# A change to a kernel

A Trainium2 kernel in raw Bass. Each change is traced through the code before it is run; then its result is given, and at the end why.

## The inputs

From the reference program:

~~~python
D_MODEL = 1024
BATCH = 1
SEQ = 512
DEPTH = 2
GRID_W = 64
CTX_LEN = 256
HEAD_DIM = 64
MIX_HALF = D_MODEL // 2
N_MOD = 9
D_FF = ((8 * D_MODEL // 3 + 127) // 128) * 128
EPS = 1e-6
ROPE_THETA = 10000.0
NEG = -1e30
N_EVEN = (DEPTH + 1) // 2
N_ODD = DEPTH // 2
A_HEADS = MIX_HALF // HEAD_DIM
A_KV_HEADS = A_HEADS // 4
WINDOW = 128
A_BLOCK = 128
A_W = A_HEADS * HEAD_DIM
A_KV = A_KV_HEADS * HEAD_DIM
B_GROUPS = MIX_HALF // HEAD_DIM
B_CHUNK = 128
B_W = B_GROUPS * HEAD_DIM
EVEN_SPLIT = [A_W, A_W + A_KV, A_W + 2 * A_KV, A_W + 2 * A_KV + B_W]
EVEN_IN = A_W + 2 * A_KV + 2 * B_W
EVEN_MIX = A_W + B_W
POOL_WINDOWS = (2, 4, 8, 16)
C_GROUPS = len(POOL_WINDOWS)
C_W = MIX_HALF
C_GROUP_W = C_W // C_GROUPS
D_HEADS = MIX_HALF // HEAD_DIM
D_W = D_HEADS * HEAD_DIM
NA_ROWS = 8
NA_COLS = 16
ODD_SPLIT = [C_W, C_W + D_W, C_W + 2 * D_W]
ODD_IN = C_W + 3 * D_W
ODD_MIX = C_W + D_W
DEPTH_2 = 1
HEAD_DIM_2 = 128
DN_HEADS = D_MODEL // 256
CONV_WIDTH = 4
CHUNK = 64
def setup_inputs(seed=0):
    out = dict(first_inputs(seed))
    for name, value in second_inputs(seed + 1).items():
        if name != "x":
            out[name + "_2"] = value
    return out
def setup_inputs(seed=0):
    import zlib
    import numpy as np
    out = dict(_drawn_inputs(seed))
    spreads = {}
    factors = {'ctx': 2.836,
     'a_q_gain': 8.0,
     'a_k_gain': 8.0,
     'a_sink': 8.0,
     'b_v_gain': 7.67,
     'b_bias': 3.44,
     'c_scale': 2.851,
     'd_q_gain': 8.0,
     'd_k_gain': 8.0,
     'd_rpb': 8.0,
     'norm_w_2': 5.685,
     'dn_dt_bias_2': 8.0,
     'dn_norm_w_2': 8.0,
     'q_norm_w_2': 8.0,
     'k_norm_w_2': 8.0}
    for name, (base, spread) in spreads.items():
        noise = np.random.default_rng([zlib.crc32(name.encode()), seed]).standard_normal(out[name].shape)
        drawn = base * np.exp(spread * noise) if base else spread * noise
        out[name] = jnp.asarray(drawn.astype(out[name].dtype))
    for name, factor in factors.items():
        out[name] = (out[name] * factor).astype(out[name].dtype)
    return out
~~~

## The kernel

This version passes the check below. Parts that the changes do not touch are left out, as marked.

~~~python
import concourse.bass as bass
from concourse import mybir
import numpy as np
from contextlib import ExitStack
P = 128
D = 1024
KD = D // P
TX, TC = 512, 256
T = TX + TC
TZ = T + 2
ZROW = T + 64
SHIFT = T
DFF = 2816
NJ = DFF // P
PARTS = ((0, 8), (8, 7), (15, 7))
EPS = 1e-6
NEG = -1e30
# ... lines 18 to 26 stand in the diff
        self.sem, self.order = sem, list(order)
    def at(self, tile, name):
        return tile // 2 * len(self.order) + self.order.index((tile % 2, name)) + 1
HALF = T // 2
SEGS = {"full+": ((0, HALF, 512 - HALF), (HALF, TZ, 512)), "full": ((0, HALF, 512 - HALF), (HALF, T, 512)),
        "x+": ((TC, 512, TC), (512, TZ, 512)), "x": ((TC, T, 0),), "own_x": ((0, TX, 0),)}
PARTS_OF = {"full": ((0, 0, TX, TC), (1, TX, T, 0)), "x+": ((0, 0, TX, TC),), "x": ((0, 0, TX, 0),)}
class Stage:
    def __init__(self, name, tiles, chunks, mode):
        self.name, self.tiles, self.chunks, self.mode = name, tiles, chunks, mode
        self.segs = SEGS[mode]
        self.parts = PARTS_OF["x" if mode == "own_x" else "full" if mode == "full+" else mode]
        self.tokens = T if mode.startswith("full") else TX
        self.biased = mode.endswith("+")
        self.origin = 512 - HALF if mode.startswith("full") else 0
        self.n = []
# ... lines 43 to 50 stand in the diff
        for i, (_, pairs) in enumerate(PARTS):
            stages += [Stage(f"ffn{f}_up{i}", 2 * pairs, KD, "full+" if f < 3 else "x"),
                       Stage(f"ffn{f}_down{i}", KD, pairs, "full" if f < 3 else "own_x")]
        if f == 0:
            stages += [Stage("ev_in", 15, KD, "full+"), Stage("ev_out", 8, KD, "full")]
        if f == 2:
            stages += [Stage("od_in_x", 8, KD, "x+"), Stage("od_in_kv", 8, KD, "full+"),
                       Stage("od_out", 8, KD, "x")]
    stages += [Stage("dn_in", 12, KD, "x"), Stage("dn_z", 4, KD, "x")]
    stages += [Stage(f"swa{h}_in", 9, KD, "x") for h in range(4)]
    stages += [Stage("swa_z", 4, KD, "x"), Stage("gates", 16, KD, "x"),
# ... lines 62 to 68 stand in the diff
        stage.n.append(tile.n)
        tiles.append(tile)
# ... lines 71 to 93 stand in the diff
        def region(size):
            a = place["at"]
            place["at"] = a + (size + 63) // 64 * 64
            return a
        def sb(name, at, shape, dt=f32):
            return nc.alloc_sbuf_tensor_at(name, [P] + list(shape), dt, offset=at)
        def words(*shape):
            return 4 * int(np.prod(shape))
# ... lines 102 to 104 left out
        RAW_AT = region(words(NRAW, WMAX))
        WH_AT = region(words(NW, WMAX))
        WL_AT = region(words(NW, WMAX))
        R_SIZE = 24 * words(T)
        R_AT = region(R_SIZE)
# ... lines 110 to 115 left out
        raw = sb("raw", RAW_AT, [NRAW, WMAX])
        wh = sb("wh", WH_AT, [NW, WMAX], f32r)
        wl = sb("wl", WL_AT, [NW, WMAX], f32r)
# ... lines 119 to 125 left out
        mod = small("mod", [2, NMOD, KD, 2])
        amul = small("amul", [2, 3, KD, 2])
        ngain = small("ngain", [2, 3, KD])
# ... lines 129 to 131 left out
        adab = small("adab", [2, NMOD * KD])
# ... lines 133 to 141 left out
        psum = ctx.enter_context(nc.psum_tensor("psum", [P, 4096], f32))
        assert place["at"] <= nc.sbuf_usable_end, place["at"]
        AQ, AK, BV, DQ, DK, CS, NW2, DNW, QN, KN, SINK = 0, 1, 2, 6, 7, 8, 12, 20, 21, 24, 27
        NHID = max(n for _, n in PARTS)
# ... lines 146 to 151 stand in the diff
        e2 = R_AT + words(15, T)
        vdup = sb("vdup", e2, [6, 2, 2, 64])
        wst = sb("wst", e2 + words(6, 256), [8, P])
        bbias = sb("bbias", e2 + words(6, 256) + words(8, P), [4, P])
# ... lines 156 to 158 left out
        assert e3 + words(6, 512) <= R_AT + words(23, T)
        ev_s = sb("ev_s", R_AT + words(7, T), [3, 640])
        ev_pt = sb("ev_pt", R_AT + words(7, T) + words(3, 640), [2, 640])
        ev_mask = sb("ev_mask", R_AT + words(7, T) + words(5, 640), [640])
        ox = sb("ox", R_AT, [8, TX])
        okv = sb("okv", R_AT + words(8, TX), [8, T])
        o2 = R_AT + words(8, TX) + words(8, T)
# ... lines 166 to 170 left out
        assert o3 + words(3, T) <= R_AT + words(23, T)
# ... lines 172 to 175 left out
        assert 3 * PADP + 4 * P <= 3 * T
        DW = TX + 4
        dn = sb("dn", R_AT, [12, DW])
# ... lines 179 to 215 left out
        assert s3 + words(4, TX) <= R_AT + words(23, T)
# ... lines 217 to 221 left out
        outb = sb("outb", sw, [4, D])
        szt = sb("szt", s2 + words(12, P), [4, TX])
        made = {}
        def S(name):
            if name not in made:
                made[name] = ctx.enter_context(nc.semaphore(name))
            return made[name]
        raw_loaded = [S(f"raw_loaded{c}") for c in range(NRAW)]
        w_hi, w_lo, tile_done, drained = S("w_hi"), S("w_lo"), S("tile_done"), S("drained")
        silu_done, gate_scaled = S("silu_done"), S("gate_scaled")
        DR, SILU = {}, {}
        for i, tile in enumerate(PROD):
            tile.slot = i % 2
            if "_up" in tile.stage.name and tile.k % 2 == 0:
                SILU[tile.n] = len(SILU) + 1
            else:
                DR[tile.n] = len(DR) + 1
            if i >= 2:
                last = PROD[i - 2].n
                if last in DR:
# ... lines 242 to 255 stand in the diff
            at = TILES[n].slot * 1024 + TILES[n].stage.origin
            return psum[:, at + a:at + b]
        def zcol(a):
            at = TC + a * P if a < TX // P else a * P - TX
            return slice(at, at + P)
        def load_tiles(sp, src):
# ... lines 262 to 285 stand in the diff
                at = TILES[n].slot * 1024
                for j, (w, x) in enumerate(((wh, xh), (wh, xl), (wl, xh))):
# ... lines 288 to 294 stand in the diff
                pe.wait_ge(w_lo, n + 1)
                if TILES[n].free:
                    pe.wait_ge(*TILES[n].free)
            first = 0
            if ready:
                first = 2
                pair = stage.n[0:2]
                for q in range(stage.chunks):
                    ready(q)
                    for n in pair:
# ... lines 305 to 307 left out
                        if q == stage.chunks - 1:
                            last.then_inc(tile_done, 1)
                    if side:
# ... lines 311 to 318 stand in the diff
                        own_ready(q)
                    last = chunk(n, q)
                    if freed and k == stage.tiles - 1 and q < stage.chunks - 1:
                        last.then_inc(freed, 1)
                last.then_inc(tile_done, 1)
                if then:
# ... lines 325 to 339 stand in the diff
            def use(n, k):
                if norm is not None and k == 0:
                    norm_factors(dve, norm)
                dve.wait_ge(tile_done, done(n))
                for g, s, e, a in stage.parts:
                    to = TC if g == 0 else 0
                    ins = nc.vector.tensor_tensor(dst[:, k, lead + s:lead + e], acc(n, a, a + e - s),
                                                  rf[:, to:to + e - s], ALU.mult)
                if stage.biased:
                    link(dve, "dve", ins)
                    for g, s, e, a in stage.parts:
                        ins = nc.vector.tensor_scalar(dst[:, k, lead + s:lead + e], dst[:, k, lead + s:lead + e],
                                                      acc(n, SHIFT + g, SHIFT + g + 1), None, ALU.add)
                ins.then_inc(drained, 1)
# ... lines 354 to 356 left out
        def residual(dve, stage, gate, n, k):
            dve.wait_ge(tile_done, done(n))
            for g, s, e, a in stage.parts:
                x, col = acc(n, a, a + e - s), gate(k, g)
                if col is None:
                    last = nc.vector.tensor_tensor(h[:, k, s:e], x, h[:, k, s:e], ALU.add)
                else:
                    last = nc.vector.scalar_tensor_tensor(h[:, k, s:e], x, col, h[:, k, s:e],
                                                          ALU.mult, ALU.add)
            last.then_inc(drained, 1)
        def drain_residual(dve, stage, gate, norm=None, split=None):
            def use(n, k):
                residual(dve, stage, gate, n, k)
                if k >= 1:
                    if split:
                        operand_lo(dve, norm, k - 1, split)
                    if norm is not None:
# ... lines 374 to 377 left out
            if norm is not None:
                add_squares(dve, norm, KD - 1, stage.tokens)
        n_sq, n_add, n_sum, n_sd, n_r, n_t, n_zf, n_hi, n_z = [S(x) for x in
# ... lines 381 to 387 stand in the diff
        def norm_scale(k):
            if k == 6:
                return lambda c, g: cols[:, NW2 + c:NW2 + c + 1]
            layer, kind = NORM_SHIFT[k]
            return lambda c, g: amul[:, layer, kind // 3, c, g:g + 1]
# ... lines 393 to 398 left out
        def add_squares(dve, k, c, tokens):
# ... lines 400 to 403 left out
            else:
                dve.wait_ge(n_add, KD * k + c)
                nc.vector.tensor_tensor(s, s, scr[:, c % 2, 0:tokens], ALU.add).then_inc(n_add, 1)
        def shift_cols(k, c):
            layer, kind = NORM_SHIFT[k]
            return (slice(c, c + 4), mod[:, layer, kind, c:c + 4, :])
        def shifts_before(k, c):
            return 2 * k + c // 4 + 1
        def operand_hi(act, k, c):
            if c % 4 == 0 and k in NORM_SHIFT:
                act.wait_ge(mod_done, MOD_OF_NORM[k] + (2 if k == 0 and c else 0))
                to, m = shift_cols(k, c)
                nc.scalar.activation(zh[:, to, SHIFT:TZ], m, ACT.Copy).then_inc(shift_hi, 1)
# ... lines 417 to 429 left out
        def next_operand(act, k, stage):
            def use(n, c):
                act.wait_ge(drained, DR[n])
# ... lines 433 to 435 left out
        def squares_of(act, k, stage):
            def use(n, c):
                act.wait_ge(drained, DR[n])
# ... lines 439 to 450 left out
        def norm_roots(act, k):
            act.wait_ge(n_sum, k + 1)
            at = norm_first(k)
            nc.scalar.activation(rf[:, at:T], psum[:, NPS + at:NPS + T], ACT.Sqrt,
                                 bias=eps_c[:, 0:1], scale=1.0 / D).then_inc(n_sd, 1)
# ... lines 456 to 475 left out
        def norm_act(act, k, tokens, scale, bias):
            act.wait_ge(n_sum, k + 1)
            nc.scalar.activation(ncol[:, 0:tokens // P], psum[:, NSUM:NSUM + tokens // P], ACT.Sqrt,
                                 bias=eps_c[:, 0:1], scale=1.0 / D).then_inc(n_sd, 1)
            act.wait_ge(mod_done, MOD_OF_NORM[k])
            for c in range(KD):
# ... lines 482 to 485 left out
                nc.scalar.activation(zh[:, c, TC:T], scr[:, c % 2, 0:tokens], ACT.Copy).then_inc(n_hi, 1)
# ... lines 487 to 504 left out
        NORM_OF_FFN = [0, 2, 3, 5]
# ... lines 506 to 524 left out
        def ffn_act(act, f):
            k, layer, s = NORM_OF_FFN[f], f // 2, 2 * (f % 2)
            if f == 3:
                norm_act(act, k, TX, mulcol(layer, s), modcol(layer, 3 * s))
            for up, down, pairs in ffn_parts(f):
                def silu(n, j):
# ... lines 531 to 535 left out
                    if f == 3:
                        act.wait_ge(tile_done, done(n))
# ... lines 538 to 547 left out
        def ffn_dve(dve, f):
            k, layer, s = NORM_OF_FFN[f], f // 2, 2 * (f % 2)
# ... lines 550 to 552 left out
            for up, down, pairs in ffn_parts(f):
                def hidden(n, j):
                    jj, b = j // 2, j // 2 % 2
                    p, gate = scr[:, 2 + b, 0:tok], scr[:, b, 0:tok]
                    if f < 3:
                        if pairs == f * NJ and j == 0:
                            norm_factors(dve, k)
                        dve.wait_ge(tile_done, done(n))
                        to = p if j % 2 else gate
                        ins = nc.vector.tensor_tensor(to, acc(n, 0, T), rf[:, 0:T], ALU.mult)
# ... lines 563 to 567 left out
                        for g, _, _, a in up.parts:
                            part = slice(a, a + (TX, TC)[g])
                            ins = nc.vector.scalar_tensor_tensor(p[:, part], p[:, part],
                                                                 acc(n, SHIFT + g, SHIFT + g + 1), gate[:, part],
                                                                 ALU.add, ALU.mult)
                    else:
                        if j % 2 == 0:
                            return
                        dve.wait_ge(tile_done, done(n))
                        dve.wait_ge(silu_done, pairs + jj + 1)
                        ins = nc.vector.tensor_tensor(p, gate, acc(n, 0, tok), ALU.mult)
                    ins.then_inc(drained, 1)
                    dve.wait_ge(drained, DR[n])
# ... lines 581 to 585 left out
                dve.wait_ge(mod_done, 18 * layer + 2 * (3 * s + 2) + 2)
                last = down.name.endswith("2")
                drain_residual(dve, down, lambda c, g: mod[:, layer, 3 * s + 2, c, g:g + 1],
                               AFTER_FFN[f] if last else None, norm_scale(AFTER_FFN[f]) if last else None)
        def bc(ap, shape):
            return ap.unsqueeze(2).to_broadcast(shape)
# ... lines 592 to 594 left out
        def link(eng, name, ins):
            chain[name] = chain.get(name, 0) + 1
            ins.then_inc(S(name + "_chain"), 1)
            eng.wait_ge(S(name + "_chain"), chain[name])
        consts = S("consts_loaded")
        x_in = [S(f"x_loaded{a}") for a in range(6)]
        first_loads = [(csc, "csc"), (ident, "c_ident")]
        first_in = S("first_loaded")
        const_loads = [(ones, "c_ones"), (sel64, "c_sel64"), (sel128, "c_sel128"), (perm_a, "c_perm_a"),
                       (perm_b, "c_perm_b"), (eps_c, "c_eps"), (ngain, "ngain"),
                       (cols, "cols"), (adab, "adab")]
        ada_row, ada_tr, scc_hi, scc_lo, silu_c = [S(x) for x in
# ... lines 607 to 618 stand in the diff
            pe.wait_ge(w_lo, n + 1)
            if j % 4 == 0 and b >= 2:
                pe.wait_ge(ada_row, b - 1)
            at = ADA_ACC + b % 2 * 512
# ... lines 623 to 629 stand in the diff
            b = ada_block(j, 1)
            if b is not None:
                pe.wait_ge(ada_row, b + 1)
                if b >= 1:
                    pe.wait_ge(mod_done, b)
                for i in range(4):
                    m = MT + b % 4 * 16 + i * 4
                    last = nc.tensor.transpose(psum[:, m:m + 4], adarow[0:4, b % 2, i * P:(i + 1) * P],
                                               ident[0:4, 0:4])
                last.then_inc(ada_tr, 1)
        def ada_act(act, n):
            split_hi(act, n + AHEAD)
            b = ada_block(TILES[n].k, 0)
            if b is not None:
                act.wait_ge(tile_done, done(ADA.n[4 * b + 3]))
                if b >= 2:
                    act.wait_ge(ada_tr, b - 1)
                at = ADA_ACC + b % 2 * 512
                nc.scalar.activation(adarow[0:4, b % 2, :], psum[0:4, at:at + 512], ACT.Copy).then_inc(ada_row, 1)
        def ada_dve(dve, n):
            split_lo(dve, n + AHEAD)
            b = ada_block(TILES[n].k, 2)
            if b is not None:
                layer, col = ADA_ORDER[b]
                kind, c = col // 2, slice(4 * (col % 2), 4 * (col % 2) + 4)
                dve.wait_ge(ada_tr, b + 1)
                m = mod[:, layer, kind, c, :]
# ... lines 657 to 678 stand in the diff
        def start_pe(pe):
            def transpose_rows(a):
                pe.wait_ge(x_in[a], 16)
                if a >= 2:
# ... lines 683 to 689 left out
            for j in range(ADA_START):
                if X_AT <= j < X_AT + 6:
                    transpose_rows(j - X_AT)
                ada_pe(pe, ADA.n[j])
# ... lines 694 to 699 left out
        def start_act(act):
            act.wait_ge(first_in, 16 * len(first_loads))
            nc.scalar.activation(scc[:], csc[:], ACT.Silu).then_inc(silu_c, 1)
            act.wait_ge(silu_c, 1)
            nc.scalar.activation(scc4[:, :, 0:2], scc[:], ACT.Copy).then_inc(scc_hi, 1)
            for n in range(AHEAD):
                split_hi(act, n)
            for j in range(ADA_START):
                ada_act(act, ADA.n[j])
                a = j - X_AT - 1
                if 0 <= a < 6 and a % 2 == 0:
                    act.wait_ge(x_tr, a + 1)
                    nc.scalar.activation(*x_copy(a), ACT.Copy).then_inc(x_cp[0], 1)
# ... lines 713 to 716 left out
                    square(act, 0, j - SQ_AT, T)
                if Z_AT <= j < Z_AT + 4:
                    operand_hi(act, 0, j - Z_AT)
            for c in range(4, KD):
# ... lines 721 to 726 stand in the diff
            nc.vector.tensor_tensor(scc4[:, :, 2:4], scc[:], scc4[:, :, 0:2], ALU.subtract).then_inc(scc_lo, 1)
            for n in range(AHEAD):
                split_lo(dve, n)
            scale = norm_scale(0)
            for j in range(ADA_START):
                if j == 4:
                    wait_consts(dve)
                ada_dve(dve, ADA.n[j])
# ... lines 735 to 742 left out
            for c in range(ADA_START - Z_AT - 2, KD):
# ... lines 744 to 746 left out
        hn_sq, hn_mm, hn_sd, hn_r, hn_bc, hn_n, hn_rot, hn_tmp, hn_f = [S("head_" + x) for x in
            ("sq", "sum", "root", "r", "spread", "normed", "rotated", "rot_parts", "roped")]
# ... lines 749 to 831 left out
        def heads_act(act, name, squared=0):
# ... lines 833 to 837 left out
            if gr.heads == 2:
                act.wait_ge(hn_r, gr.number + 1)
                for i, it in enumerate(gr.items):
# ... lines 841 to 843 left out
                    nc.scalar.activation(gr.sq[:, it.k % 2, 0:it.tokens].rearrange("p (n d) -> p n d", n=n),
                                         gr.rr[:, 0, it.at:it.at + n].unsqueeze(2).to_broadcast([P, n, 64]),
                                         ACT.Copy).then_inc(hn_rep, 1)
# ... lines 847 to 854 left out
        def heads_dve(dve, name):
            gr = groups[name]
            items = gr.items
            def rope(it):
# ... lines 859 to 868 left out
                nc.vector.tensor_tensor(x, x, part, ALU.add).then_inc(hn_f, 1)
# ... lines 870 to 880 left out
        def after_heads(eng, name):
            it = groups[name].items[-1]
            eng.wait_ge(hn_n, it.k + 1)
            if it.r + (it.rope is not None):
                eng.wait_ge(hn_f, it.r + (it.rope is not None))
# ... lines 886 to 919 left out
        def add_units(name, us, lag=2):
# ... lines 921 to 925 left out
        def att_pe(pe, name):
            us = units[name]
            lag = us[0].lag
            for i in range(len(us) + lag + 1):
                if i < len(us):
                    u = us[i]
                    if i >= lag:
                        pe.wait_ge(at_s, u.u - lag + 1)
# ... lines 934 to 954 left out
        def att_act(act, name):
            us = units[name]
            lag = us[0].lag
            for i in range(len(us) + lag + 1):
                if lag <= i < len(us) + lag:
# ... lines 960 to 963 left out
                    nc.scalar.activation(u.pt[:, u.u % 2, 0:len(u.vals) * P],
                                         psum[:, u.pt0:u.pt0 + len(u.vals) * P], ACT.Copy).then_inc(at_pc, 1)
# ... lines 966 to 974 left out
                if i > lag and len(us[i - lag - 1].out) == 3:
                    u = us[i - lag - 1]
                    act.wait_ge(at_pv, u.u + 1)
                    nc.scalar.activation(u.out[1], u.output()[u.out[0]], ACT.Copy).then_inc(at_hi, 1)
        def att_dve(dve, name, hi_before):
            us = units[name]
            lag = us[0].lag
            def scale_scores(u):
                w, k = len(u.vals) * P, u.u % 4
                dve.wait_ge(at_qk, u.u + 1)
                if u.i > lag:
                    dve.wait_ge(at_t, u.u - lag)
                if u.before:
                    u.before(dve)
                for n, (c, cw, m) in enumerate(u.segs):
                    if m is None:
                        ins = nc.vector.tensor_scalar(u.probs(c, cw), u.scores(c, cw), u.scale, None, ALU.mult)
                    else:
                        ins = nc.vector.scalar_tensor_tensor(u.probs(c, cw), u.scores(c, cw), u.scale, m,
# ... lines 994 to 1002 left out
            def divide(u):
                w, k = len(u.vals) * P, u.u % 4
                dve.wait_ge(at_e, u.u + 1)
                if u.sink is not None:
                    link(dve, "dve", nc.vector.tensor_tensor(rsum[:, k:k + 1], rsum[:, k:k + 1],
                                                             esink[:, k:k + 1], ALU.add))
                link(dve, "dve", nc.vector.reciprocal(rinv[:, k:k + 1], rsum[:, k:k + 1]))
                nc.vector.tensor_scalar(u.probs(u.c0, w), u.probs(u.c0, w), rinv[:, k:k + 1], None,
                                        ALU.mult).then_inc(at_p, 1)
            for i in range(len(us) + lag + 1):
                if i < len(us):
                    scale_scores(us[i])
                if lag - 1 <= i < len(us) + lag - 1:
                    divide(us[i - lag + 1])
                if i > lag:
                    u = us[i - lag - 1]
# ... lines 1019 to 1025 left out
        ev_loaded, ev_mask_in = S("ev_loaded"), S("ev_mask_loaded")
        gelu_done, v_tr, v_cp = S("gelu_done"), S("v_transposed"), S("v_copied")
        vv_tr, vv_cp, mx_mm, mx_d, mx_hi, cat_lo = [S(x) for x in
            ("vv_transposed", "vv_copied", "mix_sum", "mix_done", "mix_hi", "mix_lo")]
        EI, EO = ST["ev_in"], ST["ev_out"]
        def even_pool(pool):
            pool.wait_ge(tile_done, done(EI.n[0] - 1))
            pool.dma_start(ropea[:], t["c_ropea"]).then_inc(ev_loaded, 16)
            pool.dma_start(wst[:], t["wst"]).then_inc(ev_loaded, 16)
# ... lines 1035 to 1040 stand in the diff
                r0 = hd % 2 * 64
                r = slice(r0, r0 + 64)
                g = hd // 4
                q, k = ev[r, hd // 2, :], ev[r, 4 + g, :]
# ... lines 1045 to 1047 left out
                for n in range(6):
                    s = slice(n * P, (n + 1) * P)
                    out = (r, zh[r, hd // 2, zcol(n)], zl[r, hd // 2, zcol(n)])
                    if n < 4:
# ... lines 1052 to 1054 left out
                        tiles = list(range(lo, n + 1)) + [4, 5]
                        if n < 3:
                            keys.append((q[:, s], k[:, (n + 1) * P:(n + 2) * P], 512, P))
                            tiles.append(n + 1)
                        w = len(tiles) * P
                        us.append(Unit(keys=keys, c0=c0, segs=[(c0, w, ev_mask[:, c0:c0 + w])],
                                            scale=0.125, vals=[val(x) for x in tiles], sink=sink,
# ... lines 1062 to 1069 left out
        def even_pe(pe):
            products(pe, EI, zh, zl, **beside_first(pe, 1))
            pe.wait_ge(drained, all_drained(EI))
# ... lines 1073 to 1101 left out
            products(pe, EO, zh, zl, freed=z_free)
        def even_act(act):
            act_tiles(act, EI, lambda n, k: norm_roots(act, 1) if k == 0 else None)
            act.wait_ge(drained, all_drained(EI))
# ... lines 1106 to 1113 left out
            for a in range(6):
                act.wait_ge(vv_tr, a + 1)
                nc.scalar.activation(vvt[:, a, :], psum[:, a % 2 * 512:a % 2 * 512 + 512], ACT.Copy)\
                    .then_inc(vv_cp, 1)
            for a in range(6):
                act.wait_ge(mx_d, a + 1)
                nc.scalar.activation(zh[:, 4:8, zcol(a)],
                                     scr[:, a % 2, 0:512].rearrange("p (m n) -> p m n", m=4), ACT.Copy)\
                    .then_inc(mx_hi, 1)
            att_act(act, "even")
            def squares_before(n, k):
# ... lines 1125 to 1130 stand in the diff
                    act.wait_ge(z_free, c + 1)
                else:
                    act.wait_ge(drained, DR[EO.n[c]])
                operand_hi(act, 2, c)
            square(act, 2, KD - 1, T)
        def even_dve(dve):
# ... lines 1137 to 1145 left out
            for a in range(6):
# ... lines 1147 to 1149 left out
                for g in range(2):
                    r = slice(64 * g, 64 * g + 64)
                    ins = nc.vector.tensor_tensor(b[r], mix[r, :, g, :], bbias[r], ALU.add)
                    link(dve, "dve", ins)
# ... lines 1154 to 1160 left out
            dve.wait_ge(mod_done, 12)
# ... lines 1162 to 1200 left out
        def odd_pool(pool):
            pool.wait_ge(n_sum, 5)
            pool.wait_ge(tile_done, done(OX.n[0] - 1))
# ... lines 1204 to 1209 left out
        def odd_pe(pe):
            products(pe, OX, zh, zl, **beside_first(pe, 4))
            products(pe, OKV, zh, zl)
            pe.wait_ge(drained, all_drained(OKV))
# ... lines 1214 to 1243 left out
        def odd_dve(dve):
            drain_to(dve, OX, ox, norm=4)
            dve.wait_ge(drained, all_drained(OX))
# ... lines 1247 to 1280 left out
            dve.wait_ge(mod_done, 30)
            drain_residual(dve, OO, lambda c, g: mod[:, 1, 5, c, g:g + 1], 5)
# ... lines 1283 to 1290 left out
        BETA, SPX, SPM, SPE, GG, EAL, NAB = 0, 1, 2, 3, 4, 5, 6
# ... lines 1292 to 1311 left out
        def dn_pool(pool):
            pool.wait_ge(tile_done, done(DI.n[0] - 1))
# ... lines 1314 to 1468 left out
        def dn_pair_dve(dve, pair):
# ... lines 1470 to 1472 left out
            def done(ins, name, a):
                ins.then_inc(dd.sem, 1)
                dve.wait_ge(dd.sem, dd.at(a, name))
# ... lines 1476 to 1479 left out
            for a in pair:
# ... lines 1481 to 1506 left out
                tt(buf["ke"][:], bank4(5), bc(dncol[:, sm + 1, 4:8], full), ALU.mult).then_inc(dd.sem, 1)
# ... lines 1508 to 1536 left out
        def dn_pe(pe):
# ... lines 1538 to 1551 left out
            pe.wait_ge(drained, all_drained(DZ))
# ... lines 1553 to 1569 left out
        def dn_act(act):
            def conv_silu(m):
                act.wait_ge(conv_d, m + 1)
                nc.scalar.activation(dn[:, m, 4:DW], cacc[:, m % 2, :], ACT.Silu).then_inc(conv_s, 1)
# ... lines 1574 to 1584 left out
            nc.scalar.activation(wbah[:], wba[:], ACT.Copy).then_inc(ba_w, 1)
# ... lines 1586 to 1590 left out
            act.wait_ge(drained, all_drained(DZ))
            nc.scalar.activation(dz[:], dz[:], ACT.Silu).then_inc(z_silu, 1)
# ... lines 1593 to 1607 left out
            nc.scalar.activation(odnh[:], dz[:], ACT.Copy).then_inc(dn_hi, 1)
        sp_s, sp_d = S("softplus_act"), S("softplus_dve")
        def dn_dve(dve):
            dve.wait_ge(tile_done, done(DI.n[0] - 1))
            link(dve, "dve", nc.vector.memset(dn[:, :, 0:4], 0.0))
            def conv(n, m):
                if m == 0:
                    dve.wait_ge(dn_loaded, 32)
                dve.wait_ge(drained, DR[n])
# ... lines 1617 to 1620 left out
                for j in range(1, 4):
                    ins = nc.vector.scalar_tensor_tensor(c, dn[:, m, 1 + j:1 + j + TX], wconv[:, m, j:j + 1], c,
# ... lines 1623 to 1625 left out
                ins.then_inc(conv_d, 1)
# ... lines 1627 to 1652 left out
            ins = nc.vector.tensor_tensor(row(GG), row(SPX), mid(dncol[:, EAL, 0:4], 4), ALU.mult)
            ins.then_inc(gates_d, 1)
# ... lines 1655 to 1669 left out
        def sw_units(hd):
            us = []
            for n in (1, 3, 2, 0):
# ... lines 1673 to 1676 left out
                for j, (g, a) in enumerate(blocks):
                    if j and j % 4 and blocks[j - 1][0] == g:
                        q, k, c, w = keys.pop()
                        first = blocks[j - w // P][1]
# ... lines 1681 to 1698 left out
        def swa_pe(pe):
            pe.wait_ge(dn_lo, 1)
            for hd in range(4):
# ... lines 1702 to 1709 left out
                pe.wait_ge(drained, all_drained(SW[hd]))
# ... lines 1711 to 1722 left out
        def swa_act(act):
            for hd in range(4):
                gr = groups[f"swa{hd}"]
                def squares(n, k):
                    if k < 6:
                        act.wait_ge(drained, DR[n])
# ... lines 1729 to 1732 left out
                for g in range(3):
                    act.wait_ge(svt_tr, 3 * hd + g + 1)
                    nc.scalar.activation(svt[:, g], psum[:, 2048 + g % 2 * 1024:2560 + g % 2 * 1024]
                                         .rearrange("p (a n) -> p a n", a=4), ACT.Copy).then_inc(svt_cp, 1)
# ... lines 1737 to 1755 left out
        def tail_pe(pe):
# ... lines 1757 to 1761 left out
            def transpose_chunk(c):
                pe.wait_ge(drained, DR[OU.n[c]])
# ... lines 1764 to 1778 left out
        def tail_act(act):
            def z_silu_of(n, k):
                act.wait_ge(drained, DR[n])
                nc.scalar.activation(szt[:, k], szt[:, k], ACT.Silu).then_inc(sz_silu, 1)
            act_tiles(act, SZ, z_silu_of)
            act.wait_ge(sz_m, 1)
            nc.scalar.activation(osh[:], oswa[:], ACT.Copy).then_inc(os_hi, 1)
            def sigmoid_of(n, k):
                act.wait_ge(drained, DR[n])
# ... lines 1788 to 1790 left out
            def upper(n, k):
                act.wait_ge(mg_d, k + 1)
                nc.scalar.activation(zh[:, k, TC:T], gt[:, k, :], ACT.Copy).then_inc(mg_hi, 1)
            act_tiles(act, BS, upper)
            def copy_rows(half):
                for a in range(4):
                    act.wait_ge(o_tr, 4 * half + a + 1)
                    nc.scalar.activation(outb[:, a, half * 512:half * 512 + 512],
                                         psum[:, a * 1024 + 512:a * 1024 + 1024], ACT.Copy).then_inc(o_cp, 1)
            act_tiles(act, OU, lambda n, k: copy_rows(0) if k == 5 else None)
            copy_rows(1)
        def tail_dve(dve):
# ... lines 1803 to 1810 left out
            def gate_dn(n, k):
                dve.wait_ge(tile_done, done(n))
                nc.vector.tensor_tensor(gt[:, k, :], acc(n, 0, TX), gt[:, k, :], ALU.mult).then_inc(drained, 1)
            dve_tiles(dve, BD, gate_dn)
            def gate_swa(n, k):
                dve.wait_ge(tile_done, done(n))
                nc.vector.tensor_tensor(gt[:, 8 + k, :], acc(n, 0, TX), gt[:, 8 + k, :], ALU.mult)\
                    .then_inc(drained, 1)
                dve.wait_ge(drained, DR[n])
                nc.vector.tensor_tensor(gt[:, k, :], gt[:, k, :], gt[:, 8 + k, :], ALU.add).then_inc(mg_d, 1)
# ... lines 1821 to 1825 left out
        def tail_sp(sp):
            for half in range(2):
                for a in range(4):
                    sp.wait_ge(o_cp, 4 * half + a + 1)
                    sp.dma_start(t["out"][a * P:(a + 1) * P, half * 512:half * 512 + 512],
                                 outb[:, a, half * 512:half * 512 + 512]).then_inc(o_st, 16)
            sp.wait_ge(o_st, 8 * 16)
        block = ctx.enter_context(nc.Block())
        @block.sync
        def _(sp):
# ... lines 1836 to 1842 stand in the diff
                    f, i = int(name[3]), int(name[-1])
                    return t["wup"][f][2 * PARTS[i][0] + k] if "_up" in name else t[f"wdn{i}"][f][k]
                if name.startswith("od_in"):
                    return t["od_in"][k + (8 if name == "od_in_kv" else 0)]
                if name.startswith("swa") and name.endswith("_in"):
                    return t["w2_sw"][int(name[3])][k]
                return sources[name][k]
            load_tiles(sp, source)
            tail_sp(sp)
# ... lines 1852 to 1894 left out
def shape_constants():
# ... lines 1896 to 1903 left out
        for first in heads:
# ... lines 1905 to 1914 left out
    row, col = (tok // 64).astype(f), (tok % 64).astype(f)
# ... lines 1916 to 1929 left out
    c["c_ev_mask"] = np.concatenate([neg(k >= q), z, z, z, neg(k <= q)], 1)
# ... lines 1931 to 1934 left out
    c["c_smask"] = np.stack(sm, 1)
    cnt = np.zeros((4, TX), f)
    for g, w in enumerate((2, 4, 8, 16)):
        lo, hi = np.clip(tok - w // 2, 0, TX), np.clip(tok + w - w // 2, 0, TX)
        cnt[g] = f(1) / (hi - lo).astype(f)
    c["c_pcnt"] = np.broadcast_to(cnt[None], (P, 4, TX)).copy()
# ... lines 1941 to 1945 left out
    c["c_dmask"] = np.stack(dm, 1).astype(f)
    return c
def tiles(w, chunks):
    k, n = w.shape
    return np.ascontiguousarray(w.reshape(chunks, P, n // P, P).transpose(2, 1, 0, 3).reshape(n // P, P, chunks * P))
def lay_out(inp):
    f = {k: np.asarray(v) for k, v in inp.items()}
    a = shape_constants()
# ... lines 1954 to 1961 stand in the diff
    up = np.stack([np.stack([tiles(g[:, :DFF], KD), tiles(g[:, DFF:], KD)], 1) for g in gu])
    a["wup"] = np.ascontiguousarray(up.reshape(4, 2 * NJ, P, D))
    for i, (at, pairs) in enumerate(PARTS):
        a[f"wdn{i}"] = np.stack([tiles(w[at * P:(at + pairs) * P], pairs) for w in wd])
    w = f["ev_w_in"][0]
    k0, k1 = w[:, 512:576], w[:, 576:640]
    a["ev_in"] = tiles(np.concatenate([w[:, :512], k0, k0, k1, k1, w[:, 640:]], 1), KD)
    a["ev_out"] = tiles(f["ev_w_out"][0], KD)
    a["wst"] = np.ascontiguousarray(f["b_ws"][0].transpose(2, 0, 1))
    a["bbias"] = np.ascontiguousarray(np.repeat(f["b_bias"][0].reshape(4, 2, P).transpose(1, 0, 2), 64, 0))
    a["od_in"] = tiles(f["od_w_in"][0], KD)
    a["od_out"] = tiles(f["od_w_out"][0], KD)
    a["wpool"] = np.ascontiguousarray(f["c_w_pool"][0].transpose(1, 0, 2))
# ... lines 1975 to 1980 left out
    a["nbias"] = np.ascontiguousarray(np.where(ok, nb, np.float32(NEG)).reshape(8, P, 1024))
    w2 = f["w_in_2"][0]
    a["w2_dn"] = tiles(w2[:, 0:1536], KD)
    a["w2_z"] = tiles(w2[:, 1536:2048], KD)
    a["wba"] = np.ascontiguousarray(w2[:, 2048:2056].reshape(KD, P, NBA).transpose(1, 0, 2))
    qkv = w2[:, 2056:2056 + 4608].reshape(D, 3, 3, 4, P)
    a["w2_sw"] = np.stack([tiles(qkv[:, :, :, hd].reshape(D, 9 * P), KD) for hd in range(4)])
    a["w2_sz"] = tiles(w2[:, 6664:7176], KD)
    a["w2_ga"] = tiles(w2[:, 7176:9224], KD)
    a["w2_bd"] = tiles(f["w_branch_dn_2"][0], 4)
    a["w2_bs"] = tiles(f["w_branch_swa_2"][0], 4)
    a["w2_out"] = tiles(f["w_out_2"][0], KD)
# ... lines 1993 to 2016 left out
~~~

## The check

Each version is built for the chip and then run in the instruction-level simulator with its race detector on. The run must end, and the outputs must be finite and agree with the reference within bounds. A version can fail by a data race, a semaphore race, a deadlock, NaN or inf, wrong values, a read of memory that it has not written, or a refusal by the build. The simulator fills memory that was never written with NaN and refuses most reads of bytes that still belong to an earlier tile. The race detector takes semaphore waits and drains, with what follows from them, as order. Queue order serves between TensorE's matmuls and transposes, except in the row-tile case below; on another engine it does not order a compute instruction's write after an earlier compute instruction's read, whatever the distance. It also counts as data races, when nothing orders them, two engines on one PSUM bank and 32-partition quadrant, reads included; two matmuls from different row tiles of one tiling mode into one bank and quadrant; and two Pool instructions in which different Q7 cores both read or both write the same 16 partitions, the cores being counted from each operand's start partition. A wait on an engine's compute instruction covers its earlier compute instructions. Most reads of SBUF or PSUM bytes last written under another tensor's name are refused, padding included.

## Change 1, to the kernel above

~~~diff
--- before.py
+++ after.py
@@ -18,9 +18,8 @@
 NMOD = 9
 WMAX = KD * P
 NRAW, NW, AHEAD = 4, 3, 2
-ADA_TILES = 144
 ADA_START = 16
-ADA_FFN = 64
+MODS = {"ffn0": 48, "ffn1": 40, "ffn2": 40}
 NBA = 8
 class Steps:
     def __init__(self, sem, order):
@@ -43,8 +42,8 @@
 class Tile:
     def __init__(self, n, stage, k):
         self.n, self.stage, self.k = n, stage, k
-        self.words = stage.chunks * P if stage.name != "ada" else 2 * 512
-        self.slot, self.free = None, None
+        self.words = {"ada": 2 * 512, "mod": D}.get(stage.name, stage.chunks * P)
+        self.slot, self.free, self.p = None, None, None
 def plan():
     stages = []
     for f in range(4):
@@ -62,7 +61,7 @@
                Stage("br_dn", 8, 4, "own_x"), Stage("br_swa", 8, 4, "own_x"), Stage("out", 8, KD, "x")]
     return stages
 def stream(stages):
-    ada = Stage("ada", ADA_TILES, 2, "own_x")
+    ada, mods = Stage("ada", ADA_START, 2, "own_x"), Stage("mod", sum(MODS.values()), KD, "own_x")
     tiles, left = [], 0
     def add(stage):
         tile = Tile(len(tiles), stage, len(stage.n))
@@ -71,23 +70,25 @@
     for _ in range(ADA_START):
         add(ada)
     for s in stages:
-        if s.name in ("ffn0_up0", "ffn1_up0"):
-            left = ADA_FFN
+        if s.name.endswith("up0"):
+            left = MODS.get(s.name[:4], 0)
         for k in range(s.tiles):
             if left and not (s.name.endswith("up0") and k < 2):
-                add(ada)
+                add(mods)
                 left -= 1
             add(s)
-    assert len(ada.n) == ADA_TILES
-    return tiles, ada
+    for p, tile in enumerate(x for x in tiles if x.stage is not mods):
+        tile.p = p
+    assert len(mods.n) == mods.tiles
+    return tiles, ada, mods
 def build(nc, t):
     f32, f32r = mybir.dt.float32, mybir.dt.float32r
     ALU, ACT, AX = mybir.AluOpType, mybir.ActivationFunctionType, mybir.AxisListType
     STAGES = plan()
     ST = {s.name: s for s in STAGES}
-    TILES, ADA = stream(STAGES)
+    TILES, ADA, MODT = stream(STAGES)
     NTILES = len(TILES)
-    PROD = [x for x in TILES if x.stage is not ADA]
+    PROD = [x for x in TILES if x.stage is not ADA and x.stage is not MODT]
     ctx = ExitStack()
     with ctx:
         place = {"at": (nc.sbuf_base + 63) // 64 * 64}
@@ -146,6 +147,7 @@
         hidh = sb("hidh", R_AT, [NHID, T], f32r)
         hidl = sb("hidl", R_AT + words(NHID, T), [NHID, T], f32r)
         adarow = sb("adarow", R_AT + words(16, T), [2, 512])
+        cb = sb("cb", R_AT + words(18, T), [2, D])
         xin = sb("xin", ZH_AT, [6, D])
         rf = sb("rf", R_AT + words(23, T), [T])
         ev = sb("ev", R_AT, [15, T])
@@ -242,14 +244,16 @@
                     tile.free = (drained, DR[last])
                 else:
                     tile.free = (gate_scaled if PROD[i - 2].stage.biased else silu_done, SILU[last])
-        ADA_BEFORE, waiting = {}, []
+        MODS_BEFORE, waiting = {}, []
         for tile in TILES[ADA_START:]:
-            if tile.stage is ADA:
+            if tile.stage is MODT:
                 waiting.append(tile.n)
             else:
-                ADA_BEFORE[tile.n], waiting = waiting, []
+                MODS_BEFORE[tile.n], waiting = waiting, []
         def done(n):
-            return n + 1
+            return TILES[n].p + 1
+        def wslot(n):
+            return TILES[n].p % NW
         def all_drained(stage):
             return DR[stage.n[-1]]
         def acc(n, a, b):
@@ -262,24 +266,27 @@
             for tile in TILES:
                 n = tile.n
                 if n >= NRAW:
-                    sp.wait_ge(w_lo, done(n - NRAW))
+                    sp.wait_ge(w_lo, n - NRAW + 1)
                 sp.dma_start(raw[:, n % NRAW, 0:tile.words], src(tile)).then_inc(raw_loaded[n % NRAW], 16)
                 if 1 <= n <= 6:
                     sp.dma_start(xin[:, n - 1, :], t["xin"][:, n - 1, :]).then_inc(x_in[n - 1], 16)
         def split_hi(act, n):
-            if n >= NTILES:
+            if n >= NTILES or TILES[n].stage is MODT:
                 return
-            w = TILES[n].words
+            w, p = TILES[n].words, TILES[n].p
             act.wait_ge(raw_loaded[n % NRAW], n // NRAW * 16 + 16)
-            if n >= NW:
-                act.wait_ge(tile_done, done(n - NW))
-            nc.scalar.activation(wh[:, n % NW, 0:w], raw[:, n % NRAW, 0:w], ACT.Copy).then_inc(w_hi, 1)
+            if p >= NW:
+                act.wait_ge(tile_done, p - NW + 1)
+            nc.scalar.activation(wh[:, wslot(n), 0:w], raw[:, n % NRAW, 0:w], ACT.Copy).then_inc(w_hi, 1)
         def split_lo(dve, n):
             if n >= NTILES:
                 return
+            if TILES[n].stage is MODT:
+                mod_rows(dve, n)
+                return
             w = TILES[n].words
-            dve.wait_ge(w_hi, n + 1)
-            nc.vector.tensor_tensor(wl[:, n % NW, 0:w], raw[:, n % NRAW, 0:w], wh[:, n % NW, 0:w],
+            dve.wait_ge(w_hi, TILES[n].p + 1)
+            nc.vector.tensor_tensor(wl[:, wslot(n), 0:w], raw[:, n % NRAW, 0:w], wh[:, wslot(n), 0:w],
                                     ALU.subtract).then_inc(w_lo, 1)
         def products(pe, stage, xh, xl, ready=None, side=None, then=None, own_ready=None, freed=None):
             def chunk(n, q):
@@ -288,7 +295,7 @@
                     for s, e, to in stage.segs:
                         last = nc.tensor.matmul(
                             psum[:, at + to:at + to + e - s],
-                            w[:, n % NW, q * P:(q + 1) * P], x[:, q, s:e],
+                            w[:, wslot(n), q * P:(q + 1) * P], x[:, q, s:e],
                             start=(q == 0 and j == 0), stop=(q == stage.chunks - 1 and j == 2))
                 return last
             def weights(n):
@@ -311,8 +318,6 @@
                         side(q)
             for k in range(first, stage.tiles):
                 n = stage.n[k]
-                for m in ADA_BEFORE[n]:
-                    ada_pe(pe, m)
                 weights(n)
                 for q in range(stage.chunks):
                     if own_ready and k == 0:
@@ -325,15 +330,15 @@
                     then(k)
         def act_tiles(act, stage, use=None):
             for k, n in enumerate(stage.n):
-                for m in ADA_BEFORE[n]:
-                    ada_act(act, m)
+                for m in MODS_BEFORE[n]:
+                    split_hi(act, m + AHEAD)
                 split_hi(act, n + AHEAD)
                 if use:
                     use(n, k)
         def dve_tiles(dve, stage, use):
             for k, n in enumerate(stage.n):
-                for m in ADA_BEFORE[n]:
-                    ada_dve(dve, m)
+                for m in MODS_BEFORE[n]:
+                    split_lo(dve, m + AHEAD)
                 split_lo(dve, n + AHEAD)
                 use(n, k)
         def drain_to(dve, stage, dst, lead=0, norm=None, then=None):
@@ -381,7 +386,7 @@
             ("norm_sq", "norm_added", "norm_sum", "norm_sd", "norm_r", "norm_t", "norm_zf", "norm_hi", "norm_z")]
         n_spr, mod_done, shift_hi, z_free = S("norm_spread"), S("mod_done"), S("shift_hi"), S("z_free")
         SQ_ALL = 2
-        NPS, NSUM, MT, ADA_ACC = 2048, 3072, 2816, 3072
+        NPS, NSUM, MT, ADA_ACC, MOD_AT = 2048, 3072, 2816, 3072, 3072
         MOD_OF_NORM = {0: 2, 1: 10, 2: 16, 3: 22, 4: 28, 5: 34}
         NORM_TOKENS = {0: T, 1: T, 2: T, 3: T, 4: T, 5: TX, 6: TX}
         NORM_SHIFT = {0: (0, 0), 1: (0, 3), 2: (0, 6), 3: (1, 0), 4: (1, 3)}
@@ -607,12 +612,50 @@
             ("ada_row", "ada_tr", "silu_c_hi", "silu_c_lo", "silu_c")]
         x_tr, x_cp = S("x_transposed"), [S("x_copied_act"), S("x_copied_dve")]
         ADA_ORDER = [(0, b) for b in (0, 2, 1, 3)] + [(0, b) for b in range(4, 18)] + [(1, b) for b in range(18)]
-        ADA_ENDS = (ADA_START, ADA_START + ADA_FFN, ADA_TILES)
+        cb_in, cb_silu = S("c_rows_loaded"), S("c_rows_silu")
         def ada_block(j, lag):
-            if j + 1 in ADA_ENDS:
+            if j + 1 == ADA_START:
                 return j // 4
-            b = j // 4 - 1
-            return b if j % 4 == lag and 4 * b + 4 not in (0,) + ADA_ENDS else None
+            return j // 4 - 1 if j % 4 == lag and j >= 4 else None
+        def c_rows_pool(pool, times):
+            if times:
+                pool.wait_ge(tile_done, done(EO.n[0]))
+                pool.wait_ge(drained, DR[EO.n[0]])
+            pool.dma_start(cb[:], t["c_rows"]).then_inc(cb_in, 16)
+        def c_rows_act(act, times):
+            act.wait_ge(cb_in, 16 * times + 16)
+            nc.scalar.activation(cb[:], cb[:], ACT.Silu).then_inc(cb_silu, 1)
+        def mod_rows(dve, n):
+            j = TILES[n].k
+            b, i = ADA_START // 4 + j // 4, j % 4
+            layer, col = ADA_ORDER[b]
+            kind, c = col // 2, 4 * (col % 2)
+            both = 1 if layer == 1 and kind >= 5 else 2
+            dve.wait_ge(raw_loaded[n % NRAW], n // NRAW * 16 + 16)
+            dve.wait_ge(cb_silu, 1 if j < MODS["ffn0"] else 2)
+            dve.wait_ge(w_lo, n)
+            w = raw[:, n % NRAW, :]
+            for g in range(both):
+                last = nc.vector.scalar_tensor_tensor(w if g == both - 1 else psum[:, MOD_AT:MOD_AT + D], w, 1.0,
+                                                      cb[:, g, :], ALU.mult, ALU.mult,
+                                                      accum_out=mod[:, layer, kind, c + i, g:g + 1])
+            last.then_inc(w_lo, 1)
+            if i == 3:
+                dve.wait_ge(w_lo, n + 1)
+                m = mod[:, layer, kind, c:c + 4, 0:both]
+                mod_finish(dve, layer, kind, slice(c, c + 4), both, nc.vector.tensor_tensor(
+                    m, m, bc(adab[:, layer, kind * KD + c:kind * KD + c + 4], [P, 4, both]), ALU.add))
+        def mod_finish(dve, layer, kind, c, both, ins):
+            m = mod[:, layer, kind, c, 0:both]
+            if kind % 3 == 1:
+                link(dve, "dve", ins)
+                ins = nc.vector.scalar_tensor_tensor(amul[:, layer, kind // 3, c, 0:both], m, 1.0,
+                                                     bc(ngain[:, layer, kind // 3, c], [P, 4, both]),
+                                                     ALU.add, ALU.mult)
+            elif kind in (2, 8):
+                link(dve, "dve", ins)
+                ins = nc.vector.tensor_scalar(m, m, 0.5, None, ALU.mult)
+            ins.then_inc(mod_done, 1)
         def ada_pe(pe, n):
             j = TILES[n].k
             b = j // 4
@@ -623,7 +666,7 @@
             for c in range(2):
                 for i, w in enumerate((wh, wl)):
                     last = nc.tensor.matmul(psum[0:4, at:at + 512], scc4[:, j % 4 * 2 + c, :],
-                                            w[:, n % NW, c * 512:(c + 1) * 512],
+                                            w[:, wslot(n), c * 512:(c + 1) * 512],
                                             start=(j % 4 == 0 and c == 0 and i == 0),
                                             stop=(j % 4 == 3 and c == 1 and i == 1))
             last.then_inc(tile_done, 1)
@@ -657,22 +700,14 @@
                 both = psum[:, MT + b % 4 * 16:MT + b % 4 * 16 + 16].rearrange("p (c n) -> p c n", n=4)
                 link(dve, "dve", nc.vector.tensor_tensor(
                     m, both[:, :, 0:2], bc(adab[:, layer, kind * KD + c.start:kind * KD + c.stop], [P, 4, 2]), ALU.add))
-                ins = nc.vector.tensor_tensor(m, m, both[:, :, 2:4], ALU.add)
-                if kind % 3 == 1:
-                    link(dve, "dve", ins)
-                    ins = nc.vector.scalar_tensor_tensor(amul[:, layer, kind // 3, c], m, 1.0,
-                                                         bc(ngain[:, layer, kind // 3, c], [P, 4, 2]),
-                                                         ALU.add, ALU.mult)
-                elif kind in (2, 8):
-                    link(dve, "dve", ins)
-                    ins = nc.vector.tensor_scalar(m, m, 0.5, None, ALU.mult)
-                ins.then_inc(mod_done, 1)
+                mod_finish(dve, layer, kind, c, 2, nc.vector.tensor_tensor(m, m, both[:, :, 2:4], ALU.add))
         def start_sp(sp):
             for dst, src in first_loads:
                 sp.dma_start(dst[:], t[src]).then_inc(first_in, 16)
         def start_pool(pool):
             for dst, src in const_loads:
                 pool.dma_start(dst[:], t[src]).then_inc(consts, 16)
+            c_rows_pool(pool, 0)
         def wait_consts(eng):
             eng.wait_ge(consts, 16 * len(const_loads))
         X_AT, SQ_AT, Z_AT = 2, 9, 11
@@ -721,6 +756,7 @@
                 operand_hi(act, 0, c)
                 if c > 4:
                     square(act, 0, c, T)
+            c_rows_act(act, 0)
             wait_consts(act)
         def start_dve(dve):
             dve.wait_ge(scc_hi, 1)
@@ -1035,6 +1071,7 @@
             pool.dma_start(bbias[:], t["bbias"]).then_inc(ev_loaded, 16)
             pool.wait_ge(cat_lo, 6)
             pool.dma_start(ev_mask[:], t["c_ev_mask"]).then_inc(ev_mask_in, 16)
+            c_rows_pool(pool, 1)
         def ev_units():
             us = []
             for hd in range(8):
@@ -1125,6 +1162,8 @@
                 if k:
                     act.wait_ge(drained, DR[EO.n[k - 1]])
                     square(act, 2, k - 1, T)
+                if k == 5:
+                    c_rows_act(act, 1)
             act_tiles(act, EO, squares_before)
             for c in range(KD):
                 if c < KD - 1:
@@ -1836,7 +1875,7 @@
             start_sp(sp)
             sources = {"ev_in": t["ev_in"], "ev_out": t["ev_out"], "od_out": t["od_out"],
                        "dn_in": t["w2_dn"], "dn_z": t["w2_z"], "swa_z": t["w2_sz"], "gates": t["w2_ga"],
-                       "br_dn": t["w2_bd"], "br_swa": t["w2_bs"], "out": t["w2_out"], "ada": t["ada_w"]}
+                       "br_dn": t["w2_bd"], "br_swa": t["w2_bs"], "out": t["w2_out"], "ada": t["ada_w"], "mod": t["mod_w"]}
             def source(tile):
                 name, k = tile.stage.name, tile.k
                 if name.startswith("ffn"):
@@ -1954,8 +1993,11 @@
     a["xin"] = np.ascontiguousarray(np.concatenate([f["x"][0], f["ctx"][0]]).reshape(6, P, D).transpose(1, 0, 2))
     a["csc"] = np.ascontiguousarray(np.stack([f["c"][0], f["c_ctx"]], -1).reshape(KD, P, 2).transpose(1, 0, 2))
     aw = f["ada_w"].reshape(2, 4, 2, P, 18, 512).transpose(0, 4, 1, 3, 2, 5).reshape(2, 18, 4, P, 1024)
-    first = [0, 2, 1, 3] + list(range(4, 18))
-    a["ada_w"] = np.ascontiguousarray(np.concatenate([aw[0][first], aw[1]]).reshape(ADA_TILES, P, 1024))
+    first = [0, 2, 1, 3]
+    a["ada_w"] = np.ascontiguousarray(aw[0][first].reshape(ADA_START, P, 1024))
+    rows = f["ada_w"].transpose(0, 2, 1).reshape(2 * NMOD * KD, P, D)
+    a["mod_w"] = np.ascontiguousarray(rows[ADA_START:])
+    a["c_rows"] = np.ascontiguousarray(np.broadcast_to(np.stack([f["c"][0], f["c_ctx"]]), (P, 2, D)))
     a["adab"] = np.ascontiguousarray(f["ada_b"].reshape(2, NMOD * KD, P).transpose(2, 0, 1))
     a["ngain"] = np.ascontiguousarray(f["norm_g"].reshape(2, 3, KD, P).transpose(3, 0, 1, 2))
     gu, wd = f["ffn_w_gu"].reshape(4, D, 2 * DFF), f["ffn_w_down"].reshape(4, DFF, D)
~~~

### Trace

1. The hunks, in order.
 - Constants: `ADA_TILES` and `ADA_FFN` go; `MODS` gives 48 + 40 + 40 = 128 tiles.
 - `Tile`: "mod" tiles have D = 1024 words; new index `p`.
 - `stream`: mod tiles sit among ffn0, ffn1 and ffn2 tiles; `p` numbers the others.
 - `cb` [2, D] at R_AT + 18 rows; `adarow` unchanged.
 - `done`, `wslot`, `load_tiles`, `split_hi`, `split_lo`: `tile_done` and `w_hi` count `p`, `w_lo` counts `n`.
 - `products`, `act_tiles`, `dve_tiles`: no PE work for mod tiles.
 - `MOD_AT` = 3072, PSUM banks 6 and 7.
 - `ada_block`, `c_rows_pool`, `c_rows_act`, `mod_rows`, `mod_finish`: new semaphores `cb_in` and `cb_silu`, plus DVE dot products.
 - `start_*`, `even_pool` and `squares_before` load `cb` twice; sources and `lay_out` add `mod_w` and `c_rows`.

2. Plan. ADA tiles are n = 0..15. ffn0_up0 tiles 0 and 1 are n = 16 and 17, the first mod is n = 18, the next up tile n = 19 (p = 18). ffn0 has 44 up and 24 down tiles, 66 of them eligible, and 48 mods fit. `left` reaches 0 well before ev_in, so `EI.n[0] - 1` is a down tile whose `p` is an integer. The same holds at `OX.n[0] - 1`: 40 fit in 66. ffn3 gets 0.

3. Layout. `rows` is [2, 9216, 1024] cut into 144 tiles of [128, 1024], and `rows[16:]` has 128. For j = 0: b = 4, `ADA_ORDER[4]` = (0, 4), kind 2, c 0, which is row tile 16. For j = 56: b = 18, (1, 0), row tile 72, the first of layer 1. For j = 127: b = 35, (1, 17), kind 8, c + i = 7, row tile 143. The first sixteen ADA tiles cover kinds 0 and 1. The indices agree.

4. Counts. `w_lo` gets one increment per n: from the subtract for weight tiles, from `last.then_inc(w_lo, 1)` for mods, always on DVE in n order. SP's `w_lo, n - NRAW + 1` frees raw slot n % 4 after tile n - 4, mod or not. PE's `pe.wait_ge(w_lo, n + 1)` still holds. `w_hi` has one per p and is awaited at p + 1. `wslot` reuse at p waits for `tile_done` p - 2, that is tile p - 3. These are consistent.

5. Can the ahead scheme lock? DVE handling n = 16 calls `split_lo(18)`, a mod, which waits for `raw_loaded[2]` at 80: SP needs `w_lo` 15, already made. `cb_silu` 1 comes at the end of `start_act`, whose waits concern the start phase. For j = 48, `cb_silu` 2 comes from ACT at EO k == 5, after Pool's DMA, which waits for EO tile 0 only. The first read is during ffn1_up0 tile 0, later in DVE's stream. No cycle appears.

6. `mod_done`: 4 from ADA, 16 after ffn0, 26 after ffn1, 36 after ffn2. The gate of ffn0 needs 6: two blocks, 8 mods, and up0 holds 14. ffn1's gate needs 18, two blocks past 16. ffn2's needs 24, already met. Norms 1 to 5 need 10, 16, 22, 28 and 34, met in time. The unwritten ctx column (layer 1, kind ≥ 5) has no visible reader: `od_out` and `own_x` have only g = 0.

7. `cb` bytes: offsets 55296 to 63488 in R. `hidl` ends at 49152, `adarow` at 53248, `rf` begins at 70656, so the ffn phase is clear. In the even phase `wst` (52224 to 56320) and `bbias` (to 58368) overlap it. The second load waits for `tile_done` and `drained` of EO tile 0, which cover the earlier PE and DVE reads. `even_pool`'s own loads follow `tile_done` of the last ffn0 tile, whose PE waited on `w_lo` past every mod. The whole of `cb` is rewritten under its own name before each use. Some even tensors' definitions are left out; those bytes cannot be checked further.

8. PSUM 3072 to 4096. Tile slots use banks 0 to 3; `NPS` and `MT` lie in banks 4 and 5. ADA's last use of banks 6 and 7 is ACT's copy for b = 3; DVE waited for `ada_tr` 4, which follows `ada_row` 4. The scratch output is fp32, a 4-byte dtype as the Trainium skill (PSUM) requires of VectorE writes there. In `mod_rows` both tensor inputs are in SBUF and start at partition 0. The rules of `accum_out` on this instruction are not settled by what is printed.

9. Ordering within one mod tile. For n = 18, `both` = 2. DVE waits `raw_loaded`, `cb_silu` and `w_lo, 18`. Then g = 0 reads `w` = raw[:, 2, :] and writes psum 3072..4096 and mod[..., 0:1]. Then g = 1 reads `w` and `cb[:, 1, :]`, and its output is `w if g == both - 1`, that is raw[:, 2, :] itself. Is the write by g = 1 ordered after the read by g = 0? Only `last.then_inc(w_lo, 1)` follows the loop; g = 0 increments nothing, and no `link` or wait stands between the two trips. The next wait comes after g = 1.

10. Does anything else supply that order? Both instructions are on VectorE, and the check states that queue order on an engine other than TensorE does not order a write after an earlier read. The Trainium skill (VectorE: DVE Perf Modes) likewise says that the DRAIN is a start-to-start gap and not a data-visibility fence. All 4 KiB per partition of the raw slot overlap. So this is an unordered read and write of SBUF, present on every schedule for each mod tile with `both` = 2.

11. The same question between tiles: g = 0 of the next mod rewrites psum 3072..4096. `dve.wait_ge(w_lo, n)` waits for tile n - 1, and a wait covers the engine's earlier instructions, so the previous dump is ordered. This also shows that the wait was placed per tile, not per trip.

12. `mod_finish`: at i == 3 DVE waits `w_lo, n + 1`, then the add, then `link`, then the scale or `amul`. The accumulators of i = 0..2 are covered. g = 0's accumulator is covered through g = 1's increment. These close.

13. Weighing. Indices, counts, `cb` lifetimes and banks hold as far as printed. The fault left is in `mod_rows`: the second product overwrites the raw tile in place with no wait after the first product's read of it. It is met at the first mod tile, n = 18, in ffn0, before any output exists. Values would probably come out right on a queue run in order, so the race detector is the part that should object. The forecast is a data race on `raw`.

Verdict before the run: it fails with a data race (chance of passing: 13 in 100).

### Result

The version passed the check. It also gave the right result on a Trainium2 chip.

## Why change 1 passed

A near version failed with a data race:

~~~text
RaceCondition: Single-core race (core 0)
WRITE(psum) without proper synchronization with prior op WRITE(psum) which is DVE instruction #59, but this WRITE is only synchronized with DVE instructions through #55.
Prior Instruction I-4452 : DVE TensorScalarPtr wait:S[c_rows_silu]>=1 out=[dt.float32@psum_set+3072:[[4096, 128], [1, 1024]], dt.float32@mod_62_set+32:[[288, 128], [1, 1]]] in=[dt.float32@raw_52_set+2048:[[4096, 128], [1, 1024]], 1, dt.float32@cb_81_set:[[2048, 128], [1, 1024]]] op0=AluOpType.mult reverse0=False op1=AluOpType.mult reverse1=False apply_transpose=False is_tensor_scalar_addr=False is_scalar_tensor_tensor=True is_tensor_tensor_scan=False negate_second_output=False 
[cut]
~~~

From that version to this one:

~~~diff
--- before.py
+++ after.py
@@ -634,7 +634,9 @@
             dve.wait_ge(raw_loaded[n % NRAW], n // NRAW * 16 + 16)
             dve.wait_ge(cb_silu, 1 if j < MODS["ffn0"] else 2)
+            dve.wait_ge(w_lo, n)
+            w = raw[:, n % NRAW, :]
             for g in range(both):
-                last = nc.vector.scalar_tensor_tensor(psum[:, MOD_AT:MOD_AT + D], raw[:, n % NRAW, :], 1.0, cb[:, g, :],
-                                                      ALU.mult, ALU.mult,
+                last = nc.vector.scalar_tensor_tensor(w if g == both - 1 else psum[:, MOD_AT:MOD_AT + D], w, 1.0,
+                                                      cb[:, g, :], ALU.mult, ALU.mult,
                                                       accum_out=mod[:, layer, kind, c + i, g:g + 1])
             last.then_inc(w_lo, 1)
~~~

The riskiest place is the pair of products in `mod_rows`. With `both` = 2, two DVE instructions follow each other with no wait between them.

The near version sent both outputs to `psum[:, MOD_AT:MOD_AT + D]`. Its message names the first as I-4452, DVE #59, writing `psum_set+3072` and `mod_62_set+32`, with `raw_52_set+2048` as input. That is kind 2, column 0, g = 0, raw slot 2: the first mod tile, n = 18. The later write was ordered only through #55. It is cut off, but is likely g = 1 of the same tile. The message reports two unordered writes to the same PSUM bytes. If the later one is g = 1, as the printed code suggests, being on one engine does not order them.

Now `w if g == both - 1 else psum[...]` gives each trip its own destination, so of the pair only g = 0 writes PSUM. `dve.wait_ge(w_lo, n)` orders that write after the previous mod tile's. In `stream` a mod tile always follows a weight tile, so it is the subtract of tile n - 1 that raises `w_lo` to n, and a wait on it covers the earlier DVE products too. The in-place write is safe towards the refill: `last.then_inc(w_lo, 1)` follows it, and SP waits `w_lo, n - NRAW + 1`.

No printed line orders g = 1's write of `w` after g = 0's read. The detector did not report that pair. Why is not shown; likely g = 1's own read of the same bytes stands in for the earlier read. The chip run was right as well.

The trace in hindsight. Step 10 went wrong. It took g = 1's output `w` against g = 0's input `w` and called it a race "present on every schedule". It applied the check's sentence on a write after an earlier read without separating a plain overwrite from an instruction that also reads the bytes it overwrites. Here `w` is both output and input of g = 1. The code showed that difference; how the detector treats it was assumed, and the printed rule read alone does point to a race.

Step 10 also leaned on the skill's DRAIN warning. The cases measured there are reads after writes, so it does not establish a hazard for a write after a read. Step 13 and the verdict repeat step 10's reading and fall with it.

Step 11 found the real protection between tiles. Step 9 quoted the split of destinations but never asked what it prevents: two PSUM writes in a row. Step 8 left out `NSUM`, also 3072; its printed uses, in `norm_act`, include ffn3's norm, which comes after the last mod tile. Steps 2 to 7 recount correctly.

To carry over. Where one-engine reductions discard their full-size output, check that any two discards, whatever the distance, go to different bytes or have between them a wait that covers the earlier one or an explicit drain. Judge an in-place output separately from a plain overwrite, since this run accepted it after an earlier read of the same bytes.
